# A change to a kernel

A Trainium2 kernel in raw Bass. Each change is traced through the code before it is run; then its result is given, and at the end why.

## The inputs

From the reference program:

~~~python
D_MODEL = 1024
BATCH = 1
SEQ = 256
DEPTH = 2
N_BRANCH = 4
HEAD_DIM = 64
BRANCH_WIDTH = D_MODEL // N_BRANCH
N_HEADS = BRANCH_WIDTH // HEAD_DIM
NORM_EPS = 1e-6
RW_DECAY_LORA = 64
RW_AAA_LORA = 64
RW_GATE_LORA = 128
RW_DECAY_SCALE = 0.606531
RW_LN_EPS = 64e-5
SB_BLOCK = 128
RET_CHUNK = 128
RET_GN_EPS = 1e-5
ROPE_BASE = 10000.0
CONV_WIDTH = 31
CONV_LN_EPS = 1e-5
D_FF = 2816
N_EXPERTS = 8
TOP_K = 2
D_FF_EXPERT = 1408
MOE_BLOCK = 256
RW_IN = 3 * BRANCH_WIDTH + RW_DECAY_LORA + RW_AAA_LORA + RW_GATE_LORA
SB_IN = 3 * BRANCH_WIDTH
RET_IN = 4 * BRANCH_WIDTH
CONV_IN = 2 * BRANCH_WIDTH
N_IN = RW_IN + SB_IN + RET_IN + CONV_IN
MIX_SPLITS = [RW_IN, RW_IN + SB_IN, RW_IN + SB_IN + RET_IN]
RW_SPLITS = [BRANCH_WIDTH, 2 * BRANCH_WIDTH, 3 * BRANCH_WIDTH,
             3 * BRANCH_WIDTH + RW_DECAY_LORA, 3 * BRANCH_WIDTH + RW_DECAY_LORA + RW_AAA_LORA]
DEPTH_2 = 1
N_HEADS_2 = 8
N_KV_GROUPS = 2
GROUP_SIZE = N_HEADS_2 // N_KV_GROUPS
CMP_STRIDE = 16
def setup_inputs(seed=0):
    out = dict(first_inputs(seed))
    for name, value in second_inputs(seed + 1).items():
        if name != "x":
            out[name + "_2"] = value
    return out
def setup_inputs(seed=0):
    import zlib
    import numpy as np
    out = dict(_drawn_inputs(seed))
    spreads = {}
    factors = {'rw_w2': 3.013,
     'rw_k_k': 15.136,
     'rw_ln_b': 8.0,
     'sb_q_norm': 3.072,
     'sb_k_norm': 2.737,
     'conv_b': 7.087,
     'conv_ln_b': 8.0,
     'q_norm_gain_2': 8.0,
     'k_norm_gain_2': 8.0,
     'cmp_b1_2': 8.0,
     'lru_ba_2': 64.0,
     'lru_bx_2': 45.236,
     'rel_bias_2': 5.845}
    for name, (base, spread) in spreads.items():
        noise = np.random.default_rng([zlib.crc32(name.encode()), seed]).standard_normal(out[name].shape)
        drawn = base * np.exp(spread * noise) if base else spread * noise
        out[name] = __import__('jax').numpy.asarray(drawn.astype(out[name].dtype))
    for name, factor in factors.items():
        out[name] = (out[name] * factor).astype(out[name].dtype)
    return out
~~~

## The kernel

This version passes the check below. Parts that the changes do not touch are left out, as marked.

~~~python
import concourse.bass as bass
import numpy as np
from concourse import mybir
F32 = mybir.dt.float32
U32 = mybir.dt.uint32
I32 = mybir.dt.int32
F32R = mybir.dt.float32r
ALU = mybir.AluOpType
ACT = mybir.ActivationFunctionType
AX = mybir.AxisListType
P = 128
T = 256
TT2 = T // P
D = 1024
KD = D // P
LAYERS = 2
RING = 11
# ... lines 18 to 35 left out
EXPERTS = 8
CAP = 96
# ... lines 38 to 68 left out
for _name, _n in [("ident", 128), ("ones", 128), ("eps", 8), ("iota8", 8), ("headones", 128), ("swap", 128), ("cos", 256), ("sin", 256),
                  ("decay", 1024), ("strictT", 128), ("negmask", 128), ("negtri", 128), ("negones", 128),
                  ("grams", 256), ("negstrict", HD), ("ident_pair", HD), ("resets", 256), ("iota", CAP)]:
# ... lines 72 to 74 left out
EPS_COL = {"norm": 0, "sbq": 1, "rwln": 2, "gn": 3, "one": 4}
def constants():
# ... lines 77 to 104 left out
    before = (same & (row < own)).astype(np.float32)
# ... lines 106 to 110 left out
    put("eps", np.tile(np.array([NORM_EPS, NORM_EPS * HD, RW_LN_EPS, GN_EPS, 1.0, 0, 0, 0], np.float32), (P, 1)))
    put("iota", np.tile(np.arange(1, CAP + 1, dtype=np.float32), (P, 1)))
# ... lines 113 to 123 left out
    def done(self, engine, name=None, by=1):
        self.count[engine] += by
        if name:
            assert (self.section, name) not in self.steps, name
            self.steps[self.section, name] = (engine, self.count[engine])
        return self.sem[engine], by
    def after(self, name, section=None):
        engine, n = self.known[section or self.section, name] if self.known is not None else ("pe", 1)
        return self.sem[engine], n
def program(nc, dram, known):
    plan = Plan(nc, known)
    after, done = plan.after, plan.done
# ... lines 136 to 145 left out
    h_hi, h_lo = (sbr(f"h_{part}", KD, T).rearrange("p (k t) -> p k t", k=KD) for part in ("hi", "lo"))
# ... lines 147 to 153 left out
    banks = {n: nc.alloc_psum_tensor(f"bank_{n}", [P, 512], F32)[:, :] for n in ("P0", "P1", "Z0", "Z1", "O", "C", "Y", "X")}
# ... lines 155 to 157 left out
    C = lambda name, i=0, n=None: col(cst, CCOL, name, i, n)
    eps = lambda name: C("eps", EPS_COL[name], 1)
    ident = C("ident")
    env = dict(nc=nc, plan=plan, after=after, done=done, blk_in=blk_in, blk_used=blk_used, ring=ring, cst=cst, x=x, params=params, router_gain=router_gain, token_rms=token_rms,
               ring_lo=ring_lo, w_hi=w_hi, h_hi=h_hi, h_lo=h_lo, wt=wt, parts=parts, arena=arena, arena_at=arena_at, banks=banks, C=C, eps=eps, ident=ident, dram=dram, col=col)
# ... lines 163 to 168 left out
    env.update(sem=sem)
# ... lines 170 to 216 left out
def three_passes(pe, out, hi, lo, x_hi, x_lo, start, stop):
    pe.matmul(out, hi, x_hi, start=start, stop=False, skip_group_check=True)
    pe.matmul(out, hi, x_lo, start=False, stop=False, skip_group_check=True)
    return pe.matmul(out, lo, x_hi, start=False, stop=stop, skip_group_check=True)
# ... lines 221 to 229 left out
class Blocks:
# ... lines 231 to 240 left out
    def split(self, k=KD):
        slot, part = (self.first + self.n) % RING, self.splits % len(self.slots)
# ... lines 243 to 245 left out
        return (self.slots[part].rearrange("p (k n) -> p k n", k=k),
# ... lines 247 to 281 left out
        self.done = env["sem"]("blocks_hi_parts_written", section)
# ... lines 283 to 301 left out
        self.done = env["sem"]("blocks_lo_parts_written", section)
# ... lines 303 to 315 left out
    after, done, ident, C = env["after"], env["done"], env["ident"], env["C"]
# ... lines 317 to 347 left out
def mix_section(env, layer):
    nc, dram, x, banks, h_hi, h_lo = (env[n] for n in ("nc", "dram", "x", "banks", "h_hi", "h_lo"))
    after, done, C, eps, ident, col, plan = (env[n] for n in ("after", "done", "C", "eps", "ident", "col", "plan"))
    first = MIX1_AT if layer else 0
    P0, P1, Z0, Z1, BO, BC, BY, BX = (banks[n] for n in ("P0", "P1", "Z0", "Z1", "O", "C", "Y", "X"))
# ... lines 353 to 370 left out
    S = cut(NCH, 2, HD)
# ... lines 372 to 408 left out
        env.update(dense_squares=sqx2, dense_xg=gates[:, 1], dense_rms=az[:, 0:T])
# ... lines 410 to 443 left out
    def tensor(pe):
        blocks = Blocks(env, pe, first)
        def project(bank, j, name=None):
# ... lines 447 to 509 left out
        take(BX, "kk_norm")
# ... lines 511 to 513 left out
        pe.matmul(BX, C("headones"), flat(scr), start=True, stop=True).then_inc(*done("pe", "kk_ss"))
# ... lines 515 to 517 left out
        take(BO, "g")
        pe.wait_ge(*after("lora_g_in"))
        for j in range(2):
            mm = pe.matmul(BO[:, j * T:(j + 1) * T], lora[:, 256 + j * P:256 + (j + 1) * P], pm[:, 5, :], start=True, stop=True)
# ... lines 522 to 527 left out
        take(BY, "Vst")
        for a in range(TT2):
            for j in range(2):
                mm = pe.transpose(BY[:, (2 * a + j) * P:(2 * a + j + 1) * P], vv[:, j, a * P:(a + 1) * P], ident)
        mm.then_inc(*done("pe", "vT"))
        in_proj("rq_raw")
        take(BX, "sbq_rms")
        pe.wait_ge(*after("sbq_sq"))
        pe.matmul(BX, C("headones"), flat(sbo), start=True, stop=True).then_inc(*done("pe", "sbq_ss"))
        in_proj("rk_raw")
        take(BX, "sbk_rms")
        pe.wait_ge(*after("sbk_sq"))
        pe.matmul(BX, C("headones"), flat(sbo), start=True, stop=True).then_inc(*done("pe", "sbk_ss"))
        in_proj("rg")
        take(BO, "rot_q")
        pe.wait_ge(*after("rq_raw"))
        pe.matmul(BO, C("swap"), flat(rq), start=True, stop=True).then_inc(*done("pe", "swap_q"))
# ... lines 545 to 574 left out
        def grams(cp):
            z, o, chunks = (Z0, Z1)[cp % 2], (BO, BC)[cp % 2], (2 * cp, 2 * cp + 1)
            take(z, f"gram_{cp}")
            if cp == 0:
                take(BX, "M_0")
# ... lines 580 to 584 left out
            for c in chunks:
                for own in pair_rows:
                    mm = pe.matmul(by_chunk(BX)[own, c, :], KR[:, c, 0, own], BK[:, 0, c, own], start=True, stop=True)
# ... lines 588 to 599 left out
        def squares(k):
# ... lines 601 to 609 left out
            if k < 4:
                take(BX, f"MT_{k}")
                for c in range(NCH):
                    for own in pair_rows:
                        mm = pe.matmul(by_chunk(BX)[own, c, :], m[own, c, :], mt[own, c, :], start=True, stop=True)
                mm.then_inc(*done("pe", f"p_MT_{k}"))
        def inverse(k):
            pe.wait_ge(*after(f"M_{k}"))
            pe.wait_ge(*after(f"TI_{k - 1}"))
            take(BY, f"TI_{k}")
            for c in range(NCH):
                for own in pair_rows:
                    mm = pe.matmul(by_chunk(BY)[own, c, :], M[own, k % 2, c, :], TI[own, c, :], start=True, stop=True)
            mm.then_inc(*done("pe", f"p_TI_{k}"))
        def values_before():
            take(BX, "G10V")
            for c in range(NCH):
                for j, own in enumerate(pair_rows):
                    mm = pe.matmul(by_chunk(BX)[own, c, :], G[own, c, 2, :], V[own, c, j, :], start=True, stop=True)
# ... lines 629 to 637 left out
        def attend(hh, values, weights, ready, out_name):
            b, j = (hh % 2) * HD, hh // 2
            pe.wait_ge(*after(ready))
            pe.matmul(BO[b:b + HD, j * T:(j + 1) * T], values[:, 0, hh * HD:(hh + 1) * HD], weights[:, 0:T],
                      start=True, stop=False, skip_group_check=True)
            pe.matmul(BO[b:b + HD, j * T + P:(j + 1) * T], values[:, 1, hh * HD:(hh + 1) * HD], weights[:, T:T + P],
                      start=False, stop=True, skip_group_check=True).then_inc(*done("pe", out_name))
        def ret_attend(j):
# ... lines 646 to 648 left out
            for b, own in enumerate(pair_rows):
                pe.matmul(BO[own, j * T:(j + 1) * T], rv[:, 0, (2 * j + b) * HD:(2 * j + b + 1) * HD], weights[b][:, 0:T],
                          start=True, stop=False, skip_group_check=True)
            for b, own in enumerate(pair_rows):
                pe.matmul(BO[own, j * T + P:(j + 1) * T], rv[:, 1, (2 * j + b) * HD:(2 * j + b + 1) * HD],
                          weights[b][:, T:T + P], start=False, stop=True, skip_group_check=True)\
# ... lines 655 to 665 left out
        take(BO, "ret_o")
# ... lines 667 to 695 left out
        def sb_z(hh):
# ... lines 697 to 699 left out
            pe.matmul(z[:, 0:T], sbk[b:b + HD, j, 0:P], sbq[b:b + HD, j, :], start=True, stop=False,
                      skip_group_check=True)
            pe.matmul(z[:, T:T + P], sbk[b:b + HD, j, P:T], sbq[b:b + HD, j, P:T], start=False, stop=True,
                      skip_group_check=True).then_inc(*done("pe", f"sb_z_{hh}"))
        def sb_cum(hh):
            z = Z0 if hh % 2 == 0 else Z1
            take(z, f"sb_a_{hh}")
            pe.matmul(z[:, 0:T], C("negtri"), az[:, 0:T], start=False, stop=False, skip_group_check=True)
            pe.matmul(z[:, T:T + P], C("negtri"), az[:, T:T + P], start=False, stop=False, skip_group_check=True)
            pe.matmul(z[:, P:T], C("negones"), az[:, T:T + P], start=False, stop=False, skip_group_check=True)
            if hh == 0:
                pe.wait_ge(*after("rounded_mask"))
            pe.matmul(z[:, 0:P], ident_r, negmask_r, start=False, stop=False, skip_group_check=True)
            pe.matmul(z[:, T:T + P], ident_r, negmask_r, start=False, stop=True, skip_group_check=True)\
# ... lines 714 to 732 left out
        def outputs():
            take(BY, "y")
            y = by_chunk(BY)
            for c in range(1, NCH):
                for j, own in enumerate(pair_rows):
                    pe.matmul(y[own, c, :], KR[:, c, 1, own], S[:, c, j, :], start=(c == 1), stop=False, skip_group_check=True)
            pe.wait_ge(*after(f"sa_{NCH - 1}"))
            for c in range(NCH):
                for j, own in enumerate(pair_rows):
                    pe.matmul(y[own, c, :], G[own, c, 3, :], V[own, c, j, :], start=False, stop=False, skip_group_check=True)
                    mm = pe.matmul(y[own, c, :], G[own, c, 1, :], sa[own, c, j, :], start=False, stop=True, skip_group_check=True)
# ... lines 744 to 767 left out
        take(BO, "sb_out")
# ... lines 769 to 816 left out
    def scalar(a):
# ... lines 818 to 837 left out
        act(az[:, 0:T], Z1[:, 0:T], ACT.Sqrt, "x_rms", scale=1.0 / D, bias=eps("norm"))
# ... lines 839 to 872 left out
        act(kn, pair(BX), ACT.Sqrt, "kk_norm")
        hi.upto(16)
        a.wait_ge(*after("cum"))
        act(eP, cumL, ACT.Exp, scale=-RW_SCALE)
        act(eN, cumL, ACT.Exp, scale=RW_SCALE)
        act(eM, prev, ACT.Exp, "decays", scale=-RW_SCALE)
# ... lines 879 to 883 left out
        act(gg, pair(BO), ACT.Copy, "g")
# ... lines 885 to 903 left out
        act(sbqn, pair(BX), ACT.Sqrt, "sbq_rms", bias=eps("sbq"))
# ... lines 905 to 913 left out
        act(sbkn, pair(BX), ACT.Sqrt, "sbk_rms", scale=1.0 / HD, bias=eps("norm"))
# ... lines 915 to 928 left out
        for cp in range(NCH // 2):
            hi.upto(28 + 2 * cp)
            a.wait_ge(*after(f"p_BK_{cp}"))
            act(BK[:, :, 2 * cp:2 * cp + 2, :], quad((BO, BC)[cp % 2]).rearrange("p (c w) n -> p w c n", w=2), ACT.Copy, f"BK_{cp}")
# ... lines 933 to 950 left out
        act(rq, pair(BO), ACT.Copy, "ret_o")
# ... lines 952 to 955 left out
        act(G10V, by_chunk(BX), ACT.Copy, "G10V", scale=-1.0)
# ... lines 957 to 963 left out
        act(rq, pair(Z1), ACT.Sqrt, "ret_std", scale=1.0 / HD, bias=eps("gn"))
# ... lines 965 to 969 left out
        act(at_[:, 0:T], Z0[:, 0:T], ACT.Sqrt, "conv_std", scale=1.0 / T, bias=eps("gn"))
# ... lines 971 to 976 left out
        for c in range(NCH):
            hh = c // 2
            if c % 2 == 0:
# ... lines 980 to 982 left out
                act(exz, exz, ACT.Exp, scale=-1.0)
                act(exz, exz, ACT.Ln, f"sb_ln_{hh}", bias=eps("one"))
                hi.upto(46 + 3 * hh)
            if c % 2 == 1:
# ... lines 987 to 989 left out
                act(at_, (Z0, Z1)[hh % 2][:, 0:384], ACT.Exp, f"sb_a_{hh}")
# ... lines 991 to 995 left out
        act(sbo, pair(BO), ACT.Copy, "sb_out")
        a.wait_ge(*after("y_var"))
        act(small[:, 8:16], small[:, 0:8], ACT.Sqrt, "y_std", scale=1.0 / HD, bias=eps("rwln"))
# ... lines 999 to 1022 left out
        act(az[:, 0:T], Z1[:, 0:T], ACT.Sqrt, "x2_rms", scale=1.0 / D, bias=eps("norm"))
        h_part("h2_hi", "h2")
    def vector(v):
# ... lines 1026 to 1048 left out
        def scaled_raw(q):
            v.wait_ge(*after(f"p_rw_raw{q}"))
            tt(praw[:, 2 * q:2 * q + 2, 1:T + 1], pair((P0, P1)[q]), az[:, 0:T].unsqueeze(1).broadcast_to([P, 2, T]), MUL,
# ... lines 1052 to 1121 left out
        def stack_values(c4):
            for hh in range(4):
                src = BY[c4 * CH:(c4 + 1) * CH, :].rearrange("p (a n) -> p a n", a=2)[:, :, hh * HD:(hh + 1) * HD]
# ... lines 1125 to 1139 left out
        cos, sin = (C(n).unsqueeze(1).broadcast_to([P, 2, T]) for n in ("cos", "sin"))
# ... lines 1141 to 1146 left out
        tt(scr, pair(BO), sin, MUL, "rot_q")
# ... lines 1148 to 1159 left out
        pair_ident = C("ident_pair").unsqueeze(1).broadcast_to([P, NCH, HD])
        for cp in range(NCH // 2):
            lo.upto(28 + 2 * cp)
            v.wait_ge(*after(f"p_gram_{cp}"))
            tt(G[:, 2 * cp:2 * cp + 2].rearrange("p c a n -> p c (a n)"), pair((Z0, Z1)[cp % 2]),
               C("grams").unsqueeze(1).broadcast_to([P, 2, 4 * HD]), MUL, f"gram_{cp}")
            if cp == 3:
                v.wait_ge(*after("p_M_0"))
                tt(M[:, 0], by_chunk(BX), C("negstrict").unsqueeze(1).broadcast_to([P, NCH, HD]), MUL, "M_0")
# ... lines 1169 to 1175 left out
        def mt_copy(k):
            v.wait_ge(*after(f"p_MT_{k}"))
            link(v.tensor_copy(MT[:, k % 2], by_chunk(BX)), f"MT_{k}")
        def inverse_add(k):
            v.wait_ge(*after(f"p_TI_{k}"))
            if k < 4:
                tt(TI, TI, by_chunk(BY), ADD, f"TI_{k}")
                return
            v.wait_ge(*after("TIx_zeroed"))
            for j, own in enumerate(pair_rows):
                tt(TIx[own, :, own], TI[own], by_chunk(BY)[own], ADD, "TI_4" if j else None)
# ... lines 1187 to 1266 left out
        for c in range(NCH):
            hh = c // 2
            if c:
                v.wait_ge(*after(f"p_rhs_{c}"))
                stt(rhsn, BC[:, 0:P].rearrange("p (j n) -> p j n", j=2), -1.0, G10V[:, c, :].unsqueeze(1).broadcast_to([P, 2, HD]),
# ... lines 1272 to 1276 left out
            solved = BC[:, P:2 * P].rearrange("p (j n) -> p j n", j=2) if c else BC[:, P:P + HD].unsqueeze(1).broadcast_to([P, 2, HD])
# ... lines 1278 to 1299 left out
        link(v.tensor_copy(yst, by_chunk(BY)), "y")
        link(v.tensor_reduce(small[:, 0:8], yst, AX.X, ADD))
        ts(small[:, 0:8], small[:, 0:8], 1.0 / HD, None, MUL)
        tt(yst, yst, small[:, 0:8].unsqueeze(2).broadcast_to([P, NCH, HD]), SUB)
# ... lines 1304 to 1307 left out
        tt(yst, yst, small[:, 8:16].unsqueeze(2).broadcast_to([P, NCH, HD]), MUL, "yn")
# ... lines 1309 to 1324 left out
        if layer:
            tt(env["router_gain"], R("router", 0, 64).rearrange("p (k e) -> p k e", k=KD),
               R("norm_ffn", 0, 8).unsqueeze(2).broadcast_to([P, KD, EXPERTS]), MUL, "router_gain")
# ... lines 1328 to 1349 left out
def gathered_sections(env):
    x, wt, parts, banks, rg, rt = (env[n] for n in ("x", "wt", "parts", "banks", "router_gain", "token_rms"))
    after, done, C, eps, ident, col, plan = (env[n] for n in ("after", "done", "C", "eps", "ident", "col", "plan"))
    P0, P1, Z0, Z1, BO, BC, BY, BX = (banks[n] for n in ("P0", "P1", "Z0", "Z1", "O", "C", "Y", "X"))
    QUAD = 4
    wide = lambda g: 256 if g < GROUPS - 1 else 128
    group_banks = (P0, P1)
    x_banks = (BO, BC, Z0, Z1)
# ... lines 1358 to 1360 left out
    htm = [rounded(env, cut, f"tokens_{part}", TT2, D) for part in ("hi", "lo")]
    lg, lg2, m1, m2, i1, i2, oh1, oh2, rank, over = (cut(2, 8) for _ in range(10))
    weight_and_rms = cut(2, EXPERTS, 2)
    root, dm_scaled = cut(2), cut(2)
    i1u, i2u = i1.bitcast(U32), i2.bitcast(U32)
    idx, g12 = cut(2, 2), cut(2, 2)
    dm, dm_exp, most, ss = cut(2), cut(2), cut(2), cut(2, 2)
    slot_weight = cut(EXPERTS, 2)
    chosen = rounded(env, cut, "chosen", TT2, EXPERTS)
    strictT, ones = (rounded(env, cut, f"rounded_{n}", 1, P)[:, 0, :] for n in ("strictT", "ones"))
    sel = rounded(env, cut, "selection", EXPERTS * TT2, CAP).rearrange("p (e a) s -> p e a s", a=TT2)
    back = rounded(env, cut, "slots_to_tokens", EXPERTS, T)
    env["overflow_at"] = cut.at[0]
    hE = [rounded(env, cut, f"gathered_{part}", EXPERTS * KD, CAP).rearrange("p (e k) s -> p e k s", k=KD)
          for part in ("hi", "lo")]
    sl, hid = cut(2, 256), cut(2, 256)
    hid_hi, hid_lo = (rounded(env, cut, f"expert_hidden_{part}", 4, CAP).rearrange("p (g i) s -> p g i s", g=2)
                      for part in ("hi", "lo"))
    y_hi, y_lo = (rounded(env, cut, f"expert_output_{part}", 1, D)[:, 0, :] for part in ("hi", "lo"))
    vec = cut(2, 768)
    assert cut.at[0] <= PARAMS2_AT, cut.at[0]
    squares = sl.rearrange("p a n -> p (a n)")
    env.update(gate_raw=dm, token_root=root, gate_diff=dm_scaled, expanded_x=xg, gate_exp=dm_exp, gates=g12, first=oh1, second=oh2, second_weights=over, rank=rank, tm_bank=None)
    cut.at[0] = PARAMS2_AT
    prm2 = cut(QN)
    R2 = lambda name, i=0, n=1: col(prm2, QCOL, name, i, n)
# ... lines 1387 to 1393 stand in the diff
        sp.wait_ge(*after("conv_out", "mix1"))
        sp.dma_start(prm2, env["dram"]["params2"]).then_inc(env["sem"]("params2_in"), 16)
        load_blocks(env, sp, MOE_AT, MOE_AT + RING)
        sp.wait_ge(*after("parts"))
    def routing_gpsimd(g):
        g.wait_ge(*after("x_3", "mix1"))
        g.memset(vec[0:8, 0, VEC:VEC + 1], 0.0).then_inc(*done("pool", "vec_end"))
        g.wait_ge(*after("parts"))
    def routing_tensor(pe):
        def logits(q):
            for k in (2 * q, 2 * q + 1):
                for a in range(TT2):
                    mm = pe.matmul(Z1[:, a * 8:(a + 1) * 8], x[:, k, a * P:(a + 1) * P], rg[:, k, :], start=(k + a == 0),
                                   stop=(k == KD - 1), skip_group_check=True)
                    if k + a == 0:
                        env["mix1_blocks"].release(mm)
            if q == 3:
                mm.then_inc(*done("pe", "logits"))
        def turn(q):
            for k in (2 * q, 2 * q + 1):
                for a in range(TT2):
                    mm = pe.transpose(tm_bank(a, k // 4)[:, (k % 4) * P:(k % 4 + 1) * P], x[:, k, a * P:(a + 1) * P], ident)
            if q % 2:
# ... lines 1417 to 1425 left out
        pe.matmul(Z0[:, 0:16], strictT, chosen.rearrange("p a e -> p (a e)"), start=True, stop=False, skip_group_check=True)
        pe.matmul(Z0[:, 8:16], ones, chosen[:, 0, :], start=False, stop=False, skip_group_check=True)
        pe.matmul(Z0[:, 16:24], ones, chosen[:, 0, :], start=False, stop=False, skip_group_check=True)
        pe.matmul(Z0[:, 16:24], ones, chosen[:, 1, :], start=False, stop=True, skip_group_check=True).then_inc(*done("pe", "ranks"))
        pe.wait_ge(*after("parts"))
    def routing_scalar(a):
# ... lines 1432 to 1436 left out
        a.activation(dm_exp, eps("norm").broadcast_to([P, 2]), ACT.Sqrt).then_inc(*done("act"))
        for half in range(2):
            a.wait_ge(*after(f"p_xT_{half}"))
            if half == 0:
                a.activation(htm[0][:, 0, 0:512], tm_bank(0, 0), ACT.Copy).then_inc(*done("act", "htm_hi_0_0"))
# ... lines 1442 to 1446 left out
        a.activation(root, ss[:, 0, :], ACT.Sqrt, scale=1.0 / D, bias=eps("norm")).then_inc(*done("act", "token_root"))
        a.wait_ge(*after("parts"))
    def token_low_parts(v, tt, half, t):
        c = slice(half * 512, (half + 1) * 512)
        v.wait_ge(*(after(f"htm_hi_{half}_{t}", "moe") if half + t else after("squares_0_0", "routing")))
        tt(htm[1][:, t, c], tm_bank(t, half), htm[0][:, t, c].bitcast(F32), ALU.subtract, f"htm_lo_{half}_{t}")
    def routing_vector(v):
# ... lines 1454 to 1466 left out
        iota8 = C("iota8").unsqueeze(1).broadcast_to([P, 2, 8])
        of_expert = lambda a: a.unsqueeze(2).broadcast_to([P, 2, 8])
        for logits, m, iu, oh in ((lg, m1, i1u, oh1), (lg2, m2, i2u, oh2)):
            second = oh is oh2
            if second:
                stt(lg2, oh1, NEG, lg, MUL, ADD)
            for a in range(TT2):
                link(v.max(m[:, a, :], logits[:, a, :]))
            for a in range(TT2):
                link(v.max_index(iu[:, a, :], m[:, a, :], logits[:, a, :]))
            link(v.tensor_copy(idx[:, :, int(second)], iu[:, :, 0]))
            tt(oh, iota8, of_expert(idx[:, :, int(second)]), ALU.is_equal)
        tt(chosen, oh1, oh2, ADD, "chosen")
        token_low_parts(v, tt, 0, 0)
        v.wait_ge(*after("ranks"))
        link(v.tensor_reduce(most[:, 0:1], Z0[:, 16:24], AX.X, MAX))
        ts(most[:, 1:2], most[:, 0:1], CAP + 0.5, float(EXPERTS), ALU.is_gt, MUL)
        link(v.tensor_copy(parts, most[:, 1:2]), "parts")
        stt(rank, Z0[:, 0:16].rearrange("p (a e) -> p a e", a=2), 1.0, chosen.bitcast(F32), ADD, MUL, name="rank")
        v.wait_ge(*after("squares_1_1"))
        tt(ss[:, 0, :], ss[:, 0, :], ss[:, 1, :], ADD, "token_squares")
        tt(dm, m2[:, :, 0], m1[:, :, 0], SUB, "gate_raw")
    def sync(sp):
        load_blocks(env, sp, MOE_AT + RING, SEC_AT + RING)
        sp.wait_ge(*after("vec"))
        sp.wait_ge(*after("vec_end", "routing"))
        sp.dma_start(env["dram"]["bias_vec"][0:HEADS2], vec[0:8, 0, 0:512])\
# ... lines 1494 to 1513 stand in the diff
            bank, rows = group_banks[g % 2], 8 // group_blocks(g)
            for b in range(first, last):
                hi, lo = blocks.split(rows)
                for i in range(rows):
                    k = b * rows + i
                    mm = three_passes(pe, bank[0:CAP, 0:2 * wide(g)], hE[0][:, e, k, :], hE[1][:, e, k, :], hi[:, i, :], lo[:, i, :],
                                      k == 0, k == KD - 1)
                    if i == 0:
                        blocks.release(mm)
                blocks.unreleased += 1
            if last == group_blocks(g):
                mm.then_inc(*done("pe", f"p_group_{e}_{g}"))
        def turned(e, g):
            pe.wait_ge(*after(f"hid_{e}_{g}"))
            for i in range(wide(g) // P):
                mm = pe.transpose(group_banks[g % 2][:, i * CAP:(i + 1) * CAP], hid[0:CAP, g % 2, i * P:(i + 1) * P],
                                  ident[0:CAP, 0:CAP])
            mm.then_inc(*done("pe", f"p_hidT_{e}_{g}"))
        def down(e, f):
            hi, lo = blocks.split(2)
            pe.wait_ge(*after(f"hidT_lo_{e}_{f // 2}"))
            for half, bank in enumerate((BY, BX)):
                mm = three_passes(pe, bank[0:CAP, :], hid_hi[:, f // 2 % 2, f % 2, :], hid_lo[:, f // 2 % 2, f % 2, :],
                                  hi[:, half, :], lo[:, half, :], f == 0, f == FF_TILES - 1)
# ... lines 1538 to 1542 left out
        def scatter(e):
            for q in range(4):
                if q % 2 == 0:
                    pe.wait_ge(*after(f"y_lo_{e}_{q // 2}"))
                for j in range(2):
                    k = 2 * q + j
                    for y in (y_hi, y_lo):
                        mm = pe.matmul(x_banks[q][:, j * T:(j + 1) * T], y[0:CAP, k * P:(k + 1) * P], back[0:CAP, e, :],
                                       start=(e == 0 and j == 0 and y is y_hi),
                                       stop=(e == EXPERTS - 1 and j == 1 and y is y_lo), skip_group_check=True)
# ... lines 1553 to 1556 left out
        def backs():
            pe.wait_ge(*after("hE_lo_14"))
            for q in range(4):
                for i in range(4):
                    mm = pe.transpose(x_banks[q][0:CAP, i * P:(i + 1) * P], sel[:, 2 * q + i // 2, i % 2, :].bitcast(F32), ident)
                mm.then_inc(*done("pe", f"p_back_{q}"))
        def weights():
            pe.wait_ge(*after("hE_lo_15"))
            pe.wait_ge(*after("w8"))
            for e in range(EXPERTS):
                for a in range(TT2):
                    mm = pe.matmul(BX[0:CAP, 2 * e:2 * e + 2], sel[:, e, a, :].bitcast(F32), weight_and_rms[:, a, e, :], start=(a == 0),
# ... lines 1569 to 1583 left out
            group(e, 1, 2, 4)
            if e == 0:
                pe.wait_ge(*after("slot_weight"))
            for g in range(2, 5):
                down(e, 2 * g - 4)
                down(e, 2 * g - 3)
                group(e, g, 0, 2)
                turned(e, g - 1)
                group(e, g, 2, 4)
            pe.wait_ge(*after(f"hidT_lo_{e}_3"))
            group(e, 5, 0, 2)
            turned(e, 4)
            down(e, 6)
            down(e, 7)
            turned(e, 5)
            for f in range(8, FF_TILES):
                down(e, f)
        pe.wait_ge(env["sem"]("params2_in", "routing"), 16)
        pe.wait_ge(*after(f"hidT_lo_{EXPERTS - 1}_4"))
        mm = pe.matmul(group_banks[0][0:8, 0:VEC], R2("rel", 0, 8)[0:BUCKETS + 1, :], R2("onehot", 0, VEC)[0:BUCKETS + 1, :],
                       start=True, stop=True)
        mm.then_inc(*done("pe", "p_vec"))
        scatter(EXPERTS - 1)
    EVENTS = [(3, "silu", 0), (5, "turn", 0), (7, "silu", 1), (11, "turn", 1), (13, "silu", 2), (17, "turn", 2), (19, "silu", 3),
# ... lines 1608 to 1617 stand in the diff
            g, k = n // KD, n % KD
            a.wait_ge(*after(f"p_hE_{n}"))
            a.activation(hE[0][:, g * QUAD:(g + 1) * QUAD, k, :],
                         gather_banks[n % 8][:, 0:QUAD * CAP].rearrange("p (e s) -> p e s", e=QUAD), ACT.Identity, scale=gain(k))\
             .then_inc(*done("act", f"hE_hi_{n}"))
        for e in range(EXPERTS):
            for n, kind, g in EVENTS:
                hi.upto(e * EXP_BLOCKS + n + 1 + BLOCK_LEAD)
                if kind == "silu":
                    if (e, g) == (0, 0):
                        a.wait_ge(*after("slot_weight"))
                    a.wait_ge(*after(f"p_group_{e}_{g}"))
                    a.activation(sl[0:CAP, g % 2, 0:wide(g)], group_banks[g % 2][0:CAP, 0:wide(g)], ACT.Silu,
                                 scale=slot_weight[0:CAP, e, 1:2])\
                     .then_inc(*done("act", f"silu_{e}_{g}"))
                else:
                    n_i = wide(g) // P
                    a.wait_ge(*after(f"p_hidT_{e}_{g}"))
                    a.activation(hid_hi[:, g % 2, 0:n_i, :],
                                 group_banks[g % 2][:, 0:n_i * CAP].rearrange("p (i s) -> p i s", i=n_i), ACT.Copy)\
                     .then_inc(*done("act", f"hidT_hi_{e}_{g}"))
            hi.upto((e + 1) * EXP_BLOCKS + BLOCK_LEAD)
            a.wait_ge(*after(f"p_y_{e}"))
            for half, bank in enumerate((BY, BX)):
                a.activation(y_hi[0:CAP, half * 512:(half + 1) * 512], bank[0:CAP, :], ACT.Identity,
                             scale=slot_weight[0:CAP, e, 0:1]).then_inc(*done("act", f"y_hi_{e}_{half}"))
        a.wait_ge(*after("p_vec"))
        a.activation(vec[0:8, 0, 0:VEC], group_banks[0][0:8, 0:VEC], ACT.Copy).then_inc(*done("act", "vec"))
        env["second_hi_parts"] = HiParts(env, a, SEC_AT, SEC_SPLIT, "second", raw=RAW)
    def vector(v):
        def link(ins, name=None):
            ins.then_inc(*done("dve", name))
            v.wait_ge(plan.sem["dve"], plan.count["dve"])
        tt = lambda out, a0, a1, op, name=None: link(v.tensor_tensor(out, a0, a1, op), name)
        ts = lambda out, a0, s1, s2, op0, op1=None, name=None: link(
            v.tensor_scalar(out, a0, s1, s2, op0) if op1 is None else v.tensor_scalar(out, a0, s1, s2, op0, op1), name)
        stt = lambda out, a0, s, a1, op0, op1, name=None: link(
            v.scalar_tensor_tensor(out=out, in0=a0, scalar=s, in1=a1, op0=op0, op1=op1), name)
        MUL, ADD, SUB, MAX = ALU.mult, ALU.add, ALU.subtract, ALU.max
        lo = env["expert_lo_parts"]
# ... lines 1658 to 1664 stand in the diff
        v.wait_ge(*after("token_root", "routing"))
        link(v.reciprocal(rt, root))
        tt(dm_scaled, dm, rt, MUL, "gate_diff")
        link(v.tensor_copy(weight_and_rms[:, :, :, 1], of_expert(rt)))
        for n in range(2 * KD):
            g, k = n // KD, n % KD
            if n in (13, 15):
                lo.upto(2 if n == 13 else 3)
            if n == 1:
                v.wait_ge(*after("gate_exp"))
                ts(g12[:, 0, :], dm_exp, 1.0, None, ADD)
                link(v.reciprocal(g12[:, 0, :], g12[:, 0, :]))
                tt(g12[:, 1, :], g12[:, 0, :], dm_exp, MUL)
                tt(weight_and_rms[:, :, :, 0], oh1, of_expert(g12[:, 0, :]), MUL)
                tt(over, oh2, of_expert(g12[:, 1, :]), MUL)
                tt(weight_and_rms[:, :, :, 0], weight_and_rms[:, :, :, 0], over, ADD, "w8")
            v.wait_ge(*after(f"hE_hi_{n}"))
            v.scalar_tensor_tensor(out=hE[1][:, g * QUAD:(g + 1) * QUAD, k, :],
                                   in0=gather_banks[n % 8][:, 0:QUAD * CAP].rearrange("p (e s) -> p e s", e=QUAD), scalar=gain(k),
                                   in1=hE[0][:, g * QUAD:(g + 1) * QUAD, k, :].bitcast(F32), op0=MUL, op1=SUB)\
             .then_inc(*done("dve", f"hE_lo_{n}"))
        lo.upto(3)
        for e in range(EXPERTS):
            for n, kind, g in EVENTS:
                lo.upto(e * EXP_BLOCKS + n + BLOCK_LEAD)
                if e == 0 and n == 3:
                    v.wait_ge(*after("p_slot_weight"))
                    link(v.tensor_copy(slot_weight[0:CAP].rearrange("p e i -> p (e i)"), BX[0:CAP, 0:2 * EXPERTS]), "slot_weight")
                if e == 0 and n == 11:
                    for q in range(4):
                        v.wait_ge(*after(f"p_back_{q}"))
                        v.tensor_copy(back[0:CAP, 2 * q:2 * q + 2, :].rearrange("p e t -> p (e t)"), x_banks[q][0:CAP, :])\
                         .then_inc(*done("dve", f"back_{q}"))
                if kind == "silu":
                    v.wait_ge(*after(f"silu_{e}_{g}"))
                    v.scalar_tensor_tensor(out=hid[0:CAP, g % 2, 0:wide(g)], in0=group_banks[g % 2][0:CAP, wide(g):2 * wide(g)],
                                           scalar=slot_weight[0:CAP, e, 1:2], in1=sl[0:CAP, g % 2, 0:wide(g)], op0=MUL,
                                           op1=MUL).then_inc(*done("dve", f"hid_{e}_{g}"))
                else:
                    n_i = wide(g) // P
                    v.wait_ge(*after(f"hidT_hi_{e}_{g}"))
                    v.tensor_tensor(hid_lo[:, g % 2, 0:n_i, :],
                                    group_banks[g % 2][:, 0:n_i * CAP].rearrange("p (i s) -> p i s", i=n_i),
                                    hid_hi[:, g % 2, 0:n_i, :].bitcast(F32), SUB).then_inc(*done("dve", f"hidT_lo_{e}_{g}"))
            lo.upto((e + 1) * EXP_BLOCKS + BLOCK_LEAD)
            for half, bank in enumerate((BY, BX)):
                c = slice(half * 512, (half + 1) * 512)
                v.wait_ge(*after(f"y_hi_{e}_{half}"))
                v.scalar_tensor_tensor(out=y_lo[0:CAP, c], in0=bank[0:CAP, :], scalar=slot_weight[0:CAP, e, 0:1],
                                       in1=y_hi[0:CAP, c].bitcast(F32), op0=MUL, op1=SUB).then_inc(*done("dve", f"y_lo_{e}_{half}"))
# ... lines 1715 to 1721 left out
def dense_section(env):
    x, banks, h_hi, h_lo = (env[n] for n in ("x", "banks", "h_hi", "h_lo"))
    after, done, ident, plan = (env[n] for n in ("after", "done", "ident", "plan"))
# ... lines 1725 to 1731 left out
    hid_hi, hid_lo = (rounded(env, cut, f"hidden_{part}", 3, T) for part in ("hi", "lo"))
# ... lines 1733 to 1832 left out
def overflow_section(env):
# ... lines 1834 to 1837 left out
    up_banks, Z0, Z1 = (banks["P0"], banks["P1"]), banks["Z0"], banks["Z1"]
# ... lines 1839 to 1847 left out
    dm, dm_exp, g12, oh1, oh2, over, rank, tm_bank = (env[n] for n in ("gate_diff", "gate_exp", "gates", "first", "second",
# ... lines 1849 to 1867 left out
    def tensor(pe):
# ... lines 1869 to 1872 left out
        with pe.Fori(0, EXPERTS) as e:
# ... lines 1874 to 1879 left out
            for kind, i in expert_order():
# ... lines 1881 to 1898 left out
                else:
                    block = arrived()
                    pe.wait_ge(turned_copied, pe.snap(e * GROUPS + (i // 2 + 1)))
                    for d in range(KD):
                        pe.matmul(out_banks[d // 2][:, (d % 2) * T:(d % 2 + 1) * T], block[:, d * P:(d + 1) * P], hidT[:, i, :],
                                  start=False, stop=False, skip_group_check=True)
# ... lines 1905 to 1910 left out
    def scalar(a):
        a.wait_ge(scale_steps, 2)
        a.activation(dm_exp, dm, ACT.Exp).then_inc(exponent, 1)
# ... lines 1914 to 1918 left out
    def vector(v):
        of_expert = lambda a: a.unsqueeze(2).broadcast_to([P, 2, 8])
# ... lines 1921 to 1925 left out
        v.tensor_scalar(g12[:, 0, :], dm_exp, 1.0, None, ALU.add).then_inc(weight_steps, 1)
# ... lines 1927 to 1929 left out
        v.tensor_tensor(g12[:, 1, :], g12[:, 0, :], dm_exp, ALU.mult).then_inc(weight_steps, 1)
# ... lines 1931 to 1936 left out
        v.scalar_tensor_tensor(out=wt, in0=rank, scalar=CAP + 0.5, in1=wt, op0=ALU.is_gt, op1=ALU.mult).then_inc(weight_steps, 1)
# ... lines 1938 to 1963 left out
def second_section(env):
    nc, dram, x, banks, h_hi, h_lo = (env[n] for n in ("nc", "dram", "x", "banks", "h_hi", "h_lo"))
    after, done, C, eps, ident, col, plan = (env[n] for n in ("after", "done", "C", "eps", "ident", "col", "plan"))
    P0, P1, Z0, Z1, BO, BC, BY, BX = (banks[n] for n in ("P0", "P1", "Z0", "Z1", "O", "C", "Y", "X"))
# ... lines 1968 to 2017 left out
    def turned(a, partitions=P):
# ... lines 2019 to 2059 left out
    def tensor(pe):
# ... lines 2061 to 2066 left out
        take(BX, "x_rms")
        def square_sum(q):
            for p in ([0], [1, 2, 3], [], [])[q]:
                pe.wait_ge(*after(f"sqx_{p}"))
                for k in (2 * p, 2 * p + 1):
                    mm = pe.matmul(BX[:, 0:T], C("ones"), sqx[:, k, :], start=(k == 0), stop=(k == KD - 1))
# ... lines 2073 to 2075 left out
        def tile(bank, j, waits=None):
# ... lines 2077 to 2108 left out
        take(BO, "vc_raw")
        tile(BO, 0)
        tile(BO, 1).then_inc(*done("pe", "p_kvc"))
# ... lines 2112 to 2116 left out
        take(BY, "brc")
        tile(BY, 0).then_inc(*done("pe", "p_br"))
# ... lines 2119 to 2123 left out
        take(BX, "k_rms")
        pe.wait_ge(*after("k_sq"))
        pe.matmul(BX, C("headones"), sqx[:, 4:6, :].rearrange("p j t -> p (j t)"), start=True, stop=True)\
          .then_inc(*done("pe", "k_ss"))
        take(BY, "brg")
        pe.wait_ge(*after("brc"))
        for a in range(TT2):
            mm = pe.transpose(BY[:, T + a * 24:T + (a + 1) * 24], brc[0:24, a * P:(a + 1) * P], ident[0:24, 0:24])
        mm.then_inc(*done("pe", "p_brT"))
        for i, name in enumerate(("k", "v")):
            bank = (BC, BO)[i]
# ... lines 2135 to 2152 left out
        take(BY, "kc_raw")
        pe.wait_ge(*after("hid_k"))
        for g in range(2):
            for half in range(2):
                mm = pe.matmul(BY[g * HD:(g + 1) * HD, 0:NC], w2[:, 0, half, :], hid[:, 0, half, g, :], start=(half == 0),
# ... lines 2158 to 2167 left out
        take(BY, "kc_rms")
        pe.wait_ge(*after("kc_sq"))
        pe.matmul(BY[:, 0:NC], C("headones"), krms[:, 0:NC], start=True, stop=True).then_inc(*done("pe", "kc_ss"))
# ... lines 2171 to 2181 left out
        take(BY, "csc_1")
        for i in range(8):
            j, a = i // 2, i % 2
            mm = pe.matmul(BY[:, i * 2 * NC:(i + 1) * 2 * NC], q[:, j, a * P:(a + 1) * P], kcd.rearrange("p b c -> p (b c)"),
# ... lines 2186 to 2189 left out
        for i, (w, n) in enumerate(((wa, "r"), (wx, "i"))):
            for half in range(2):
                bank = ((Z0, Z1), (BC, BO))[i][half]
# ... lines 2193 to 2199 left out
        def scores(m):
            j, br_ = m // 2, m % 2
            for b in range(2):
                take((Z0, Z1)[b], f"biased_{2 * m + b}")
            for b, own in enumerate(halves_of_rows):
                pe.matmul((Z0, Z1)[b][:, 0:P], q[own, j, 0:P], kk[own, br_, 0:P], start=True, stop=False, skip_group_check=True)
            for b, own in enumerate(halves_of_rows):
                pe.matmul((Z0, Z1)[b][:, P:P + T], q[own, j, P:T], kk[own, br_, :], start=False, stop=True,
                          skip_group_check=True).then_inc(*done("pe", f"p_scores_{2 * m + b}"))
        def first_scores(bank, j):
            pe.wait_ge(*after("k_n"))
            scores(0)
# ... lines 2212 to 2214 left out
        for b in range(4):
            bank = (BC, BO, BY, BX)[b]
# ... lines 2217 to 2220 left out
        def turn_probs(n):
            pe.wait_ge(*after(f"prob_{n}"))
            bank = (BC, BY)[n % 2]
            take(bank, f"probT_{n}")
            pr = prob[n % 2]
            pe.transpose(bank[:, 0:P], pr[:, 0:P], ident)
            pe.transpose(bank[:, P:T], pr[:, P:T], ident)
            pe.transpose(bank[:, T:T + P], pr[:, T:T + P], ident).then_inc(*done("pe", f"p_probT_{n}"))
        def gather(m):
            j, br_ = m // 2, m % 2
            bank = (BO, BX)[j // 2]
            if m % 4 == 0:
                take(bank, f"o_{m // 4}")
            out = [bank[own, (j % 2) * T:(j % 2 + 1) * T] for own in halves_of_rows]
            late = [bank[own, (j % 2) * T + P:(j % 2 + 1) * T] for own in halves_of_rows]
            if m == 0:
                for b_ in range(4):
                    pe.wait_ge(*after(f"pcT_{b_}"))
            for b in range(2):
                pe.wait_ge(*after(f"probT_{2 * m + b}"))
            if br_ == 0:
                for b, own in enumerate(halves_of_rows):
                    pe.matmul(out[b], vc[:, own], pcT[:, j + 4 * b, :], start=True, stop=False, skip_group_check=True)
            for b, own in enumerate(halves_of_rows):
                pe.matmul(out[b], vals[:, br_, 0, own], probT[b][:, 0:T], start=False, stop=False, skip_group_check=True)
            for b, own in enumerate(halves_of_rows):
                mm = pe.matmul(late[b], vals[:, br_, 1, own], probT[b][:, T:T + P], start=False, stop=(br_ == 1),
                               skip_group_check=True)
            mm.then_inc(*done("pe", f"p_o_{m}"))
# ... lines 2250 to 2261 stand in the diff
            pe.wait_ge(*after(ready))
            w = [blocks.next() for _ in range(4)]
            for i in range(4):
                bank = (P0, P1)[turn[0] % 2]
                turn[0] += 1
                take(bank, f"{name}_{i}")
                for j in range(2):
                    for c in range(4):
                        mm = pe.matmul(bank[:, j * T:(j + 1) * T], w[c][:, (2 * i + j) * P:(2 * i + j + 1) * P],
                                       src[:, c, :], start=(c == 0), stop=(c == 3))
                        if c == 0:
                            blocks.release(mm)
                mm.then_inc(*done("pe", f"p_{name}_{i}"))
            blocks.unreleased += 4
        yb_banks = (Z0, Z1, BC, BY)
        for c in range(4):
            hi, lo = blocks.split()
            pe.wait_ge(*after(f"gated_lo_{c}"))
            for d in range(KD):
                if c == 0 and d % 2 == 0:
                    take(yb_banks[d // 2], f"yb_{d // 2}")
                mm = three_passes(pe, yb_banks[d // 2][:, (d % 2) * T:(d % 2 + 1) * T], hi[:, d, :], lo[:, d, :],
                                  gated_hi[:, c, :], gated_lo[:, c, :], c == 0 and d % 2 == 0, c == 3 and d % 2 == 1)
# ... lines 2285 to 2310 left out
    def scalar(a):
# ... lines 2312 to 2326 left out
        act(rms, BX[:, 0:T], ACT.Sqrt, "x_rms", scale=1.0 / D, bias=eps("norm"))
# ... lines 2328 to 2349 left out
        act(turned(brc, 24), halves(BY[0:24, 0:T]), ACT.Copy, "brc")
        for j in range(2):
            a.wait_ge(*after(f"q{j}_ss"))
            act(tmp[:, 2 * j:2 * j + 2, :], pair((Z0, Z1)[j]), ACT.Sqrt, f"q{j}_rms", bias=eps("sbq"))
        a.wait_ge(*after("k_ss"))
        act(mg[:, 0:2, :], pair(BX), ACT.Sqrt, "k_rms", scale=1.0 / HD, bias=eps("norm"))
        a.wait_ge(*after("p_brT"))
        act(brg.rearrange("p a n -> p (a n)"), BY[:, T:T + 48], ACT.Sigmoid, "brg")
        for i, name in enumerate(("k", "v")):
            hi.upto(15 + 2 * i)
            a.wait_ge(*after(f"p_hraw_{name}"))
            act(hraw[0:2 * NC, i, :], (BC, BO)[i][0:2 * NC, 0:2 * P], ACT.Copy, f"hraw_{name}")
# ... lines 2362 to 2365 left out
            for half in range(2):
                act(hid[:, i, half].rearrange("p g c -> p (g c)"), (BC, BO)[i][:, 256 + half * 2 * NC:256 + (half + 1) * 2 * NC],
                    ACT.Silu, f"hid_{name}" if half else None, bias=R("b1", 2 * i + half))
            if i == 0:
                act(sp8[:, 4:8], sp8[:, 0:4], ACT.Exp, "lam_exp", scale=-1.0)
        a.wait_ge(*after("p_kc"))
        act(kc[:, 0:NC], BY[:, 0:NC], ACT.Copy, "kc_raw")
# ... lines 2373 to 2380 left out
        act(krms[:, 16:16 + NC], BY[:, 0:NC], ACT.Sqrt, "kc_rms", scale=1.0 / HD, bias=eps("norm"))
# ... lines 2382 to 2385 left out
        act(sc, sc, ACT.Exp, "cexp")
# ... lines 2387 to 2390 left out
        for n, out, at, lru_banks in (("r", ru, 0, (Z0, Z1)), ("i", iu, 4, (BC, BO))):
# ... lines 2392 to 2412 left out
        def exponents(n):
# ... lines 2414 to 2417 left out
            for i, (o0, w) in enumerate(((0, P), (P, T))):
                c = 2 * n + i
                a.activation(pr[:, o0:o0 + w], biased[:, n % 2, o0:o0 + w], ACT.Exp, bias=mx[:, c:c + 1],
# ... lines 2421 to 2427 left out
        def probT_copy(n):
# ... lines 2429 to 2431 left out
            a.activation(probT[n % 2], (BC, BY)[n % 2][:, 0:384], ACT.Copy).then_inc(*done("act", f"probT_{n}"))
# ... lines 2433 to 2456 left out
        for name, bank, d, n in (("x_0", Z0, 0, 2), ("x_1", Z1, 2, 2), ("x_2", BC, 4, 2), ("x_30", Z0, 6, 1)):
# ... lines 2458 to 2461 left out
    def vector(v):
# ... lines 2463 to 2489 left out
        def spread(i, name):
            for g in range(2):
                for par in range(2):
                    tt(kv2[par * HD:(par + 1) * HD, g, 0:T - par], BO[g * HD:(g + 1) * HD, i * T + par:(i + 1) * T],
                       rms[g * HD:(g + 1) * HD, par:T], MUL)
            link_pe = R("pe", 16 * i, 16).unsqueeze(2).broadcast_to([P, 16, NC])
# ... lines 2496 to 2500 left out
        for g in range(2):
            for par in range(2):
                tt(kvv[par * HD:(par + 1) * HD, g, 0:T - par], BO[g * HD:(g + 1) * HD, T + par:2 * T],
# ... lines 2504 to 2520 left out
        for g in range(2):
            tok = bass.AP(kvv.tensor, kvv[:, g, 0:1].offset, [kvv.ap[0], [2, 16], [16, NC]])
            tt(blk[:, :, g, :], tok, R("pe", 16, 16).unsqueeze(2).broadcast_to([P, 16, NC]), ADD, "blk_v" if g else None)
# ... lines 2524 to 2565 left out
        for b in range(2):
            tt(sc[:, 8 * b:8 * b + 8, :], BY[:, 0:16 * NC].rearrange("p (i b c) -> p i b c", i=8, b=2)[:, :, b, :],
               cbias[:, 8 * b:8 * b + 8, :], ADD, f"csc_{b}")
        link(v.tensor_reduce(st, sc, AX.X, MAX))
        tt(sc, sc, st.unsqueeze(2).broadcast_to([P, 16, NC]), SUB, "csub")
# ... lines 2571 to 2575 left out
        tt(sc, sc, st2.unsqueeze(2).broadcast_to([P, 16, NC]), MUL)
        for a_ in range(2):
            s = sc.rearrange("p (h a) c -> p a h c", a=2)[:, a_]
            tt(s, s, R("cmp_ok", 16 * a_, NC).unsqueeze(1).broadcast_to([P, 8, NC]), MUL, "cprob" if a_ else None)
# ... lines 2580 to 2592 left out
        def pcT_copy(b):
            v.wait_ge(*after(f"p_pcT_{b}"))
            link(v.tensor_copy(pcT[0:NC, 2 * b:2 * b + 2, :].rearrange("p h t -> p (h t)"), (BC, BO, BY, BX)[b][0:NC, :]),
# ... lines 2596 to 2650 left out
        def gated(i):
            v.wait_ge(*after("p_o_7" if i else "p_o_3"))
            tt(o[:, 2 * i:2 * i + 2, :].rearrange("p j (h t) -> p (j h) t", h=2),
               gn[:, 2 * i:2 * i + 2, :].rearrange("p j (h t) -> p (j h) t", h=2), turned((BO, BX)[i]), MUL, f"o_{i}")
# ... lines 2655 to 2659 left out
        for name, gate in (("yb", mg), ("ya", mga)):
            for i in range(4):
# ... lines 2662 to 2664 left out
                bank = pair(((Z0, Z1, BC, BY) if name == "yb" else (P1, P0, P1, P0))[i])
# ... lines 2666 to 2802 left out
~~~

## The check

Each version is built for the chip and then run in the instruction-level simulator with its race detector on. The run must end, and the outputs must be finite and agree with the reference within bounds. A version can fail by a data race, a semaphore race, a deadlock, NaN or inf, wrong values, a read of memory that it has not written, or a refusal by the build. The simulator fills memory that was never written with NaN and refuses most reads of bytes that still belong to an earlier tile. The race detector takes semaphore waits and drains, with what follows from them, as order. Queue order serves between TensorE's matmuls and transposes, except in the row-tile case below; on another engine it does not order a compute instruction's write after an earlier compute instruction's read, whatever the distance. It also counts as data races, when nothing orders them, two engines on one PSUM bank and 32-partition quadrant, reads included; two matmuls from different row tiles of one tiling mode into one bank and quadrant; and two Pool instructions in which different Q7 cores both read or both write the same 16 partitions, the cores being counted from each operand's start partition. A wait on an engine's compute instruction covers its earlier compute instructions. Most reads of SBUF or PSUM bytes last written under another tensor's name are refused, padding included.

## Change 1, to the kernel above

~~~diff
--- before.py
+++ after.py
@@ -1387,7 +1387,7 @@
     slots = env["w_hi"] + [htm[i][:, a, :] for i in range(2) for a in range(TT2)]
     tm_bank = lambda a, half: (BO, BC, BY, BX)[2 * a + half]
     env["tm_bank"] = tm_bank
-    gather_banks = (Z0, Z1, BO, BY, P0, P1, BC, BX)
+    gather_banks = (Z0, Z1, BO, P0, BY, P1, BC, BX)
     BLOCK_LEAD = 3
     def routing_sync(sp):
         sp.wait_ge(*after("x_3", "dense"))
@@ -1494,20 +1494,30 @@
           .then_inc(env["sem"]("vec_stored", "routing"), 16)
     def tensor(pe):
         pe.wait_ge(*after("rank", "routing"))
-        for n in range(2 * KD):
+        def gathered(n, part, a):
             g, k = n // KD, n % KD
-            if n == 0:
-                pe.wait_ge(*after("sel"))
+            return pe.matmul(gather_banks[n % 8][:, 0:QUAD * CAP], htm[part][:, a, k * P:(k + 1) * P],
+                             sel[:, g * QUAD:(g + 1) * QUAD, a, :], start=(part + a == 0), stop=(part + a == 2),
+                             skip_group_check=True)
+        pe.wait_ge(*after("sel_0"))
+        for n in range(4):
+            for part in range(2):
+                gathered(n, part, 0)
+        pe.wait_ge(*after("sel"))
+        pe.wait_ge(*after("htm_hi_0_1"))
+        for n in range(4):
+            gathered(n, 0, 1)
+        pe.wait_ge(*after("htm_lo_0_1"))
+        for n in range(4):
+            gathered(n, 1, 1).then_inc(*done("pe", f"p_hE_{n}"))
+        for n in range(4, 2 * KD):
             if n >= 8:
                 pe.wait_ge(*after(f"hE_lo_{n - 8}"))
-            if n in (2, 3):
-                pe.wait_ge(*after("htm_lo_0_1"))
             for part in range(2):
-                if n in (0, 4):
-                    pe.wait_ge(*after((f"htm_lo_{n // 4}_1" if part else f"htm_hi_{n // 4}_1")))
+                if n == 4:
+                    pe.wait_ge(*after("htm_lo_1_1" if part else "htm_hi_1_1"))
                 for a in range(TT2):
-                    mm = pe.matmul(gather_banks[n % 8][:, 0:QUAD * CAP], htm[part][:, a, k * P:(k + 1) * P],
-                                   sel[:, g * QUAD:(g + 1) * QUAD, a, :], start=(part + a == 0), stop=(part + a == 2))
+                    mm = gathered(n, part, a)
             mm.then_inc(*done("pe", f"p_hE_{n}"))
         blocks = Blocks(env, pe, MOE_AT, slots)
         def group(e, g, first, last):
@@ -1608,10 +1618,11 @@
               (23, "turn", 3), (25, "silu", 4), (27, "silu", 5), (27, "turn", 4), (29, "turn", 5)]
     def scalar(a):
         hi = env["expert_hi_parts"]
-        a.activation(dm_exp, eps("norm").broadcast_to([P, 2]), ACT.Exp).then_inc(*done("act"))
         for half, t in ((0, 1), (1, 0), (1, 1)):
             a.activation(htm[0][:, t, half * 512:(half + 1) * 512], tm_bank(t, half), ACT.Copy)\
              .then_inc(*done("act", f"htm_hi_{half}_{t}"))
+        a.activation(dm_exp, eps("norm").broadcast_to([P, 2]), ACT.Exp).then_inc(*done("act", "exp_table"))
+        a.wait_ge(*after("exp_table"))
         a.wait_ge(*after("gate_diff"))
         a.activation(dm_exp, dm_scaled, ACT.Exp).then_inc(*done("act", "gate_exp"))
         for n in range(2 * KD):
@@ -1658,7 +1669,7 @@
         slot_numbers = C("iota").unsqueeze(1).broadcast_to([P, EXPERTS, CAP])
         for a in range(TT2):
             tt(sel[:, :, a, :], slot_numbers, rank[:, a, :].unsqueeze(2).broadcast_to([P, EXPERTS, CAP]), ALU.is_equal,
-               "sel" if a else None)
+               "sel" if a else "sel_0")
         for half, t in ((0, 1), (1, 0), (1, 1)):
             token_low_parts(v, tt, half, t)
         of_expert = lambda a: a.unsqueeze(2).broadcast_to([P, 2, 8])
@@ -2250,12 +2261,12 @@
         for m in range(8):
             mbank = (P0, P1)[turn[0] % 2]
             turn[0] += 1
-            if m < 7:
-                scores(m + 1)
             take(mbank, f"mg_{m}")
             tile(mbank, 0)
             turn_probs(2 * m)
             turn_probs(2 * m + 1)
+            if m < 7:
+                scores(m + 1)
             tile(mbank, 1).then_inc(*done("pe", f"p_mg_{m}"))
             gather(m)
         def rows(name, src, ready):
~~~

### Trace

1. The diff, in order.
 - `gather_banks`: index 3 becomes P0 and index 4 becomes BY. The others stay: Z0, Z1, BO, then P1, BC, BX at 5, 6, 7.
 - MoE `tensor`: a helper `gathered(n, part, a)`. Trips n = 0..3 run in three phases behind `sel_0`, then `sel` and `htm_hi_0_1`, then `htm_lo_0_1`. Trips 4..15 keep the nested order.
 - MoE `scalar`: the Exp warm-up into `dm_exp` moves behind three copies, gains the name `exp_table` and a wait.
 - MoE `vector`: the a = 0 selection instruction is named `sel_0`.
 - `second_section` `tensor`: `scores(m + 1)` moves from before `take(mbank, ...)` to after the two `turn_probs`.

2. Bank readers at the start of the gather. `tm_bank(a, half)` gives (0,0)=BO, (0,1)=BC, (1,0)=BY, (1,1)=BX. Phase one writes Z0, Z1, BO, P0.
 - Z0 was last read by `stt(rank, Z0[:, 0:16]...)`, and PE opens with `pe.wait_ge(*after("rank", "routing"))`.
 - Z1 held the logits, which feed the chain to `rank`. Its reading line is not shown, but that data path precedes `chosen`, and the passing order wrote Z1 under no later wait that is tied to it.

3. Does the early write of BO (n = 2) meet a reader? It used to sit behind `htm_lo_0_1`.
 - The printed readers of its token contents are the ACT copy `htm_hi_0_0` and the DVE subtraction `token_low_parts(v, tt, 0, 0)`.
 - The subtraction waits on `squares_0_0` and is issued on DVE before `ranks` is awaited, hence before `rank`.
 - Waiting on `rank` covers it. Through `squares_0_0` it also covers the earlier ACT copy. No other printed reader of its token contents names BO, so the bank is free.

4. P0 is written at n = 3, where it used to be written at n = 4 after the `htm_*_1_1` waits. Who could still read P0?
 - Routing names only Z0, Z1 and the four token banks in its printed lines. P0's earlier contents are projections of the mixing section.
 - DVE's earlier reads precede `rank`. ACT's earlier reads precede `squares_0_0`, which DVE awaited. Both are covered by the wait on `rank`.

5. BY is now n = 4. The printed readers of its token contents are ACT's `htm_hi_0_1` and DVE's `htm_lo_0_1`.
 - PE has waited for `htm_lo_0_1` before phase three, so both finished.
 - n = 5 is P1. n = 6 is BC, read by `htm_hi_1_0` and `htm_lo_1_0`. n = 7 is BX, read by `htm_hi_1_1` and `htm_lo_1_1`.
 - At n = 4, part 1, PE waits for `htm_lo_1_1`, the last of the DVE three. The bank-and-quadrant conflict described in the Trainium skill's PSUM page cannot arise between these readers and the gather.

6. Operands of the phases.
 - Phase one reads `htm[0][:, 0, ...]` and `htm[1][:, 0, ...]`, columns k = 0..3, which are half 0 of token tile 0. Both halves of the split are complete before `rank`. `sel[:, 0:4, 0, :]` is complete at `sel_0`.
 - Phase two reads `htm[0][:, 1, 0:512]` (`htm_hi_0_1`) and `sel[..., 1, :]` (`sel`).
 - Phase three reads `htm[1][:, 1, 0:512]` (`htm_lo_0_1`).
 - Trip 4 begins half 1: part 0 behind `htm_hi_1_1`, which covers `htm_hi_1_0`, and part 1 behind `htm_lo_1_1`.

7. Flags. For each n < 4 the order is (0,0) start, (1,0), (0,1), (1,1) stop. `start` is `part + a == 0`, issued first in its own bank. Four groups are open in four different banks. By the PSUM page a `first_mm` clears only its own 2 KiB bank, so no group clears another's bits. Output width is 4*96 = 384 columns, inside 512. The sum has the same four terms in another order.

8. Later reuse.
 - Trip 8 (Z0) waits `hE_lo_0`. Trip 11 (P0) waits `hE_lo_3`, and trip 12 (BY) waits `hE_lo_4`. Trip 15 (BX) waits `hE_lo_7`.
 - Each `hE_lo_n` follows `hE_hi_n`, and both engines index `gather_banks[n % 8]`, so the permutation is consistent.
 - `backs` waits `hE_lo_14`: BO is 10, BC 14, Z0 8, Z1 9. `weights` uses BX after `hE_lo_15`.
 - The first expert group uses P0, whose last gather reader is now n = 11 rather than 12, so any old guard still covers it. P1 is unchanged. BY moved to 12, and `down` writes it only after expert work behind `slot_weight`, hence after `weights`' wait on 15.

9. Semaphore counts. `p_hE_0..3` are numbered in issue order on PE, followed by 4..15. The matmuls without increments cause no skew. Does a cycle exist? PE needs `sel_0`, `sel`, `htm_hi_0_1`, `htm_lo_0_1`. DVE produces these without a printed PE wait, and ACT issues its three copies first. No cycle.

10. `dm_exp`. The warm-up writes it, `a.wait_ge(*after("exp_table"))` orders that write, then the real Exp writes it after `gate_diff`. The routing Sqrt wrote it before `squares_0_0`, which leads through DVE to `parts`, awaited by ACT. In the MoE section DVE reads it only after `gate_exp`. The double write is closed by the new wait.

11. Second section. Trip m = 0 is now: take mbank, tile 0, `turn_probs(0)`, `turn_probs(1)`, `scores(1)`, tile 1, `gather(0)`.
 - `prob_0` and `prob_1` come from `scores(0)`, issued in `first_scores`. Trip 3: `turn_probs(6)` and `turn_probs(7)` use scores issued in trip 2. Trip 7 issues none.
 - Banks: scores use Z0, Z1; turns use BC, BY; tiles use P0, P1; gathers use BO, BX. The sequence of `take` on each bank is unchanged, so every bank keeps its chain of release names.

12. Could the move close a loop? PE now waits for `prob_{2m+1}` before it issues `p_scores_{2m+2}`. If DVE issued the bias addition of n = 2m+2 before its own step toward `prob_{2m+1}`, both would stall. Those DVE lines, and the ACT calls of `exponents` and `probT_copy`, are left out. The printed names allow pairwise processing: `biased[:, n % 2]` and `prob[n % 2]` hold exactly one pair. Nothing printed demands the next pair early, so this stays an open risk.

13. `take(mbank, f"mg_{m}")` now precedes `scores(m + 1)`. It should need the release of the tile two trips back, whose `p_mg_{m-2}` was issued long before. Where its reader sits is not shown either.

14. Weighing. The gather's riskiest new accesses are the phase-one writes of BO and P0, closed by the wait on `rank`, with DVE's earlier wait on `squares_0_0` behind it. `dm_exp` is closed by `exp_table`. The main remaining doubt is the delayed `scores(m + 1)`, which would deadlock under a one-ahead DVE order that no printed line shows. The forecast is a pass with that reservation, and deadlock as the main alternative.

Verdict before the run: it passes the check (chance of passing: 62 in 100).

### Result

The version passed the check. It also gave the right result on a Trainium2 chip.

## Why change 1 passed

A near version failed with a data race:

~~~text
PsumBankConflict: PSUM bank conflict (core 0): PE WRITE(bank_Y) and the earlier DVE READ(bank_Y) both use PSUM bank 6, partitions 0-31, and nothing orders them: the earlier instruction is DVE instruction #810 and engine PE is only synchronized with DVE instructions through #808.
Prior Instruction I-17497 : DVE TensorTensor wait:S[act_steps]>=356 out=[dt.float32r@tokens_lo_51_set+1024:[[2048, 128], [1, 512]]] in=[dt.float32@bank_Y_set:[[512, 128], [1, 512]], dt.float32@tokens_hi_50_set+1024:[[2048, 128], [1, 512]]] op=AluOpType.subtract  update:S[dve_steps]++1
[cut]
~~~

From that version to this one:

~~~diff
--- before.py
+++ after.py
@@ -1388,5 +1388,5 @@
     tm_bank = lambda a, half: (BO, BC, BY, BX)[2 * a + half]
     env["tm_bank"] = tm_bank
-    gather_banks = (Z0, Z1, BO, BY, P0, P1, BC, BX)
+    gather_banks = (Z0, Z1, BO, P0, BY, P1, BC, BX)
     BLOCK_LEAD = 3
     def routing_sync(sp):
~~~

The easiest place to break is the token bank BY. ACT copies it for `htm_hi_0_1`, and DVE subtracts from it for `htm_lo_0_1`. The new first loop writes the banks of n = 0..3 after only `after("rank", "routing")` and `after("sel_0")`, before either of those waits.

The line `gather_banks = (Z0, Z1, BO, P0, BY, P1, BC, BX)` keeps BY out of that loop. BY is first written at n = 4, after `after("htm_lo_0_1")`. BO may be early because its printed DVE reader, `token_low_parts(v, tt, 0, 0)`, precedes `rank`.

The near version had BY at index 3. Its message names a PE write of bank_Y and DVE #810, a subtraction that writes `tokens_lo` at +1024, which is token tile 1, half 0: `htm_lo_0_1`. PE was synchronized only through #808. `sel_0`, `sel` and `htm_lo_0_1` are consecutive linked DVE instructions, so #808 is likely `sel_0`, and the PE write, which the message does not identify further, is likely `gathered(3, part, 0)`.

The rule comes from the check and the message: two engines on one PSUM bank and quadrant, reads included, must be ordered. The PSUM page calls such an overlap a hardware collision. The near version on a chip is not run.

The trace in hindsight. The forecast was right. Step 5 decided it: PE passes `htm_lo_0_1` before BY at n = 4. Step 14 instead ranks BO and P0 as the riskiest writes, though the near version broke on BY.

Step 4 is false in "after the `htm_*_1_1` waits": the old part 0 write of P0 at n = 4 followed `htm_hi_1_1` only; `htm_lo_1_1` came before part 1.

Step 2 on Z1's reader, steps 3 and 4 on what `squares_0_0` covers, and step 10 on the Sqrt rest partly on left-out lines. Step 2 also omits that Z1's old first write stood behind `sel`, `htm_hi_0_1` and `htm_lo_0_1`.

The pass settles the doubts of steps 12 and 13: delaying `scores(m + 1)` past `take` and `turn_probs` causes no deadlock here.

To carry over. When matmuls are hoisted ahead of waits, list which PSUM bank each early trip writes and check that every other engine's last read of that bank is covered by the waits that remain in front of it.
